# Decoder layer with softmax attention, gated linear attention and squared-ReLU MLP

A Trainium2 kernel in Tile, and a series of changes to it. Each change is traced through the code, then its result is given.

The kernel runs one layer over 544 tokens: input projections feed softmax attention and gated linear attention, an output projection follows, and then a squared-ReLU MLP in eight groups. `slot_main` emits most of the projections one weight tile at a time; their weights arrive in three rotating `raw` tiles, and each operand is split into a float32r high part and a low part, of which TensorE multiplies three of the four products. For the first seven MLP groups `down_pair` forms each 2×2 block product with seven multiplications (`STEPS`), using operands in `xop` and weight sums from `pair_preps`, and adds them into the 16 `acc` tiles. Attention and recurrence run as generators between the matmuls, `defer` moves work to later slots, and `alloc` and `rel` count SBUF slots while the kernel is built. The order of emission, with dependencies tracked per tile, orders writers against readers across the engines.

## The inputs

The reference program's inputs, by name, type and shape:

~~~text
x_prompt: float32 [1, 512, 2048]
x_sample: float32 [8, 4, 2048]
cache_k_win: float32 [1, 8, 2048, 8, 128]
cache_v_win: float32 [1, 8, 2048, 8, 128]
state_gla: float32 [1, 8, 4, 128, 256]
attn_norm_w: float32 [1, 2048]
w_in: float32 [1, 2048, 6160]
w_gk_up: float32 [1, 16, 512]
b_gk: float32 [1, 512]
gla_norm_w: float32 [1, 256]
att_out_norm_w: float32 [1, 1024]
w_out: float32 [1, 2048, 2048]
ffn_norm_w: float32 [1, 2048]
w_up: float32 [1, 2048, 8192]
w_down: float32 [1, 8192, 2048]
final_norm_w: float32 [2048]
~~~

## The kernel

This version passes the check below. Parts that the changes do not touch are left out, as marked.

~~~python
from contextlib import ExitStack
import numpy as np
import concourse.bass as bass
import concourse.tile as tile
from concourse import mybir
F32 = mybir.dt.float32
R32 = mybir.dt.float32r
U8 = mybir.dt.uint8
AF = mybir.ActivationFunctionType
OP = mybir.AluOpType
AX = mybir.AxisListType
D = 2048
NTOK = 544
SEQ = 512
HALF = 272
EPS = 1e-6
QSCALE = 128.0 ** -0.5
SLOPES = [2.0 ** -(h + 1) for h in range(8)]
VE = 4
NCH = 32
NROW = 320
NKV = 3
NSLOT = 70
DEBUG = 0
PROG = [0]
SQP = 0
NSQ = 2
LNEXP = "natural_log_exp_and_others"
TH_R = 1500
BG2 = 1
SG_R = 2.0
SG_R2 = 1.5
SG_C = 60
NG_A = 1
NG_G = 2
POOL_M = 15
TH_G = 2000
TH_S = 1000
LAG = 10000
NG = 2
NS = 2
MARKS = None
NRAW = 3
NWH = 3
NSLOT2 = 7
NSLOT3 = 9
SUMS = 15
POOL_SUB = 96
LEVELS = [64, 32, 16, 8, 4, 2, 1]
GQ, GK, GV, GG, GLR, AQ, AK, AV = 0, 512, 1024, 2048, 3072, 3088, 4112, 5136
def in_blocks():
    order = []
    for g in range(2):
        order += [("q", 4 * g + i, AQ + 128 * (4 * g + i)) for i in range(4)]
        for i in range(4):
            h = 4 * g + i
            order += [("k", h, AK + 128 * h), ("v", h, AV + 128 * h)]
    for h in range(4):
        order += [("gq", h, GQ + 128 * h), ("gk", h, GK + 128 * h)]
        order += [("gv", 2 * h + j, GV + 256 * h + 128 * j) for j in range(2)]
    order += [("gg", j, GG + 128 * j) for j in range(8)]
    return order
def width(ap):
    n = 1
    for x in ap.shape[1:]:
        n *= x
    return n
class Engine:
    def __init__(self, engine, key, clk):
        self.engine, self.key, self.clk = engine, key, clk
    def __getattr__(self, name):
        f = getattr(self.engine, name)
        def call(*a, **k):
            if self.key != "P":
                self.clk[self.key] = max(self.clk[self.key], self.clk["P"] - self.clk["lag"])
            self.clk[self.key] += self.cost(name, a, k)
            return f(*a, **k)
        return call
    def cost(self, name, a, k):
        n = width(a[1] if name == "tensor_reduce" else a[0])
        if self.key == "P":
            if name == "transpose":
                return 109
            if a[1].dtype == R32:
                return 116
            return 1.68 * n if n >= 128 else 426
        if self.key == "S":
            return 100 + 0.83 * n
# ... lines 89 to 92 left out
        if name == "reciprocal":
            return 60 + 6.3 * n
        return 65 + 1.07 * n + (65 if k.get("accum_out") is not None else 0)
def body(nc, tc, A):
    with ExitStack() as ctx:
        _body(ctx, nc, tc, A)
def _body(ctx, nc, tc, A):
    pool = ctx.enter_context(tc.tile_pool(name="sb", bufs=1))
    fixctx = ExitStack()
    fix = fixctx.enter_context(tc.tile_pool(name="fix", bufs=1, side="right"))
    psum = ctx.enter_context(tc.tile_pool(name="ps", bufs=1, space=bass.MemoryType.PSUM))
    ctx.enter_context(tc.manual_schedule())
    bank = [psum.tile([128, 512], F32, name=f"bank{i}") for i in range(8)]
    mbank = bank[:4]
    bfree = list(bank[4:])
    def balloc():
        return bfree.pop(0)
    def brel(*bs):
        bfree.extend(bs)
    kvctx = ExitStack()
    kvpool = kvctx.enter_context(tc.tile_pool(name="kv", bufs=NKV))
# ... lines 114 to 116 left out
    def alloc(dt=F32):
        cnt[0] += 1
        n = f"b{cnt[0]}"
        for free, p, tag, bufs in tiers:
            if free[0]:
                free[0] -= 1
                t = p.tile([128, NTOK], dt, name=n, tag=tag, bufs=bufs)
                home[id(t)] = (t, free)
                return t
        raise SystemExit(f"no slots at {slot[0]}")
    def rel(*ts):
        for t in ts:
            home.pop(id(t))[1][0] += 1
    def room():
        return sum(t[0][0] for t in tiers)
    def kv_done():
        kvctx.close()
        tiers.append(([NSLOT2], ctx.enter_context(tc.tile_pool(name="sb2", bufs=NSLOT2)), "blk2", NSLOT2))
    def fix_done():
        fixctx.close()
        tiers.append(([NSLOT3], ctx.enter_context(tc.tile_pool(name="sb3", bufs=NSLOT3, side="right")), "blk3", NSLOT3))
    vtok = fix.tile([128, 4, 256], F32, name="vtok")
    ktok = fix.tile([128, 4, 128], F32, name="ktok")
    AT = fix.tile([128, 4, 128], F32, name="AT")
    ST = fix.tile([128, 4, 256], F32, name="ST")
    cst = fix.tile([128, 546], F32, name="cst")
    ones = pool.tile([128, 128], F32, name="ones")
    msk = fix.tile([128, 8, 128], U8, name="msk")
    nw = pool.tile([128, 58], F32, name="nw")
    st = pool.tile([128, 64], F32, name="st")
    las = fix.tile([32, 128], F32, name="las")
    tas = fix.tile([32, 128], F32, name="tas")
    ktS = fix.tile([128, 4, 32], F32, name="ktS")
    dlS = fix.tile([128, 4, 8], F32, name="dlS")
# ... lines 151 to 156 left out
    V, S, G, P = (Engine(e, k, clk) for e, k in ((nc.vector, "V"), (nc.scalar, "S"), (nc.gpsimd, "G"), (nc.tensor, "P")))
    W = []
    order = in_blocks()
    for i in range(len(order)):
        for hf in range(2):
            W.append(A["win"][i, hf])
    n_in = len(W)
    wo_seq = [(0, 0), (1, 0), (0, 1), (1, 1)]
    for nb in range(2, 16):
        wo_seq += [(nb, 0), (nb, 1)]
    for nb, hf in wo_seq:
        W.append(A["wout"][nb, hf])
    n_mlp = len(W)
    for g in range(8):
        for nb in range(8):
            for hf in range(2):
                W.append(A["wup"][g * 8 + nb, hf])
        for nb in range(32 if g == 7 else 16):
            W.append(A["wdn"][g, nb % 16])
    preps, uidx, pdone = [], {}, [0]
    def prep_to(n):
        while pdone[0] < min(n, len(preps)):
            preps[pdone[0]]()
            pdone[0] += 1
    loaded = [0]
    def load():
        i = loaded[0]
        if i < len(W):
            raws[i] = pool.tile([128, 8, 128], F32, name=f"raw{i}", tag="raw", bufs=NRAW)
            nc.sync.dma_start(raws[i], W[i])
        loaded[0] += 1
    raws, whm, wlm = {}, {}, {}
    def split_w(key, r, eng):
        h = whm[key] = pool.tile([128, 4, 128], R32, name="wh%d_%d" % key, tag="wh", bufs=NWH)
        l = wlm[key] = pool.tile([128, 4, 128], R32, name="wl%d_%d" % key, tag="wl", bufs=NWH)
        clk["lag"] = 1e9
        S.activation(h, r, AF.Copy)
        eng.tensor_sub(l, r, h.bitcast(F32))
        clk["lag"] = 0.0
        spl[key] = clk[eng.key]
    def split_q(i, q):
        split_w((i, q), raws[i][:, 4 * q:4 * q + 4, :], G if 4 <= i < POOL_SUB and POOL_M >> (i % 2 * 2 + q) & 1 else V)
    def sum_tile():
        t = alloc()
        return t, t[:, :512].rearrange("p (c n) -> p c n", c=4)
    def pair_preps(i):
        v = {}
        def a(r, q):
            return raws[i + r][:, 4 * q:4 * q + 4, :]
        def sm(k, x, y, op):
            t, v[k] = sum_tile()
            (G if SUMS >> (k - 1) & 1 else V).tensor_tensor(v[k], x, y, op=op)
            v[-k] = t
        def take(u, k):
            split_w((i, u), v[k], V)
            rel(v[-k])
        def u0():
            split_w((i, 0), a(0, 0), V)
            sm(1, a(1, 0), a(1, 1), OP.add)
            sm(2, v[1], a(0, 0), OP.subtract)
        def u1():
            split_w((i, 1), a(0, 1), V)
            sm(4, a(0, 1), v[2], OP.subtract)
            sm(3, a(0, 0), a(1, 0), OP.subtract)
            load_to(i + NRAW + 1)
        def u6():
            split_w((i, 6), a(1, 1), V)
            load_to(i + NRAW + 2)
        return [u0, u1, lambda: take(2, 4), lambda: take(3, 1), lambda: take(4, 3), lambda: take(5, 2), u6]
    def load_to(n):
        while loaded[0] < n:
            load()
    i = 6
    while i < len(W):
        uidx[i] = len(preps)
        j = i - n_mlp
        if j >= 0 and j // 32 < 7 and j % 32 >= 16:
            preps += pair_preps(i)
            i += 2
        else:
            preps += [lambda i=i: split_q(i, 0), lambda i=i: split_q(i, 1)]
            i += 1
    def half(t, hf):
        return t[:, hf * HALF:(hf + 1) * HALF]
    def wops(i):
        return (lambda c: whm[i, c // 4][:, c % 4, :]), (lambda c: wlm[i, c // 4][:, c % 4, :])
    def mm(pb, w, x, start, stop, hs=(0, 1)):
        for hf in hs:
            r = P.matmul(pb[hf][:, :HALF], w, half(x, hf), start=start, stop=stop)
        if MARKS is not None:
            MARKS.append((slot[0], r.ins.name))
    spl = {}
    post = []
    slot = [0]
    later = []
    gens = []
    sgens = []
    def defer(n, fn):
        later.append((slot[0] + n, fn))
    def begin():
        due = [f for s, f in later if s <= slot[0]]
        later[:] = [(s, f) for s, f in later if s > slot[0]]
        for f in due:
            f()
    def step(lst, k=0):
        while k < len(lst):
            g = lst[k]
            try:
                if next(g) != "wait":
                    return True
                k += 1
            except StopIteration:
                lst.remove(g)
        return False
    def backlog():
        return max(clk["V"], clk["S"]) - clk["P"]
    def bg(n=1):
        if DEBUG:
            print("slot", slot[0], "room", room(), "bl", int(backlog()), {k: int(v / 1e3) for k, v in clk.items()}, [g.__name__ for g in gens[:3]], len(sgens), PROG)
        while clk["V"] + 1000 < clk["P"] + TH_S and step(sgens):
            pass
        n = 0
        for g in list(gens):
            if n >= NG or backlog() > TH_G:
                break
            if rdy.get(id(g), 0) > clk["P"] + TH_R:
                continue
            try:
                if next(g) != "wait":
                    n += 1
                    rdy[id(g)] = max(clk[e] for e in "VSG")
            except StopIteration:
                gens.remove(g)
    rdy = {}
    mrot = [0]
    def mpair():
        i = mrot[0]
        mrot[0] ^= 1
        return mbank[2 * i], mbank[2 * i + 1]
    def put_x(dst_h, dst_l, src, scale=None):
        if scale is None:
            S.activation(dst_h, src, AF.Copy)
            V.tensor_sub(dst_l, src, dst_h.bitcast(F32))
        else:
            S.activation(dst_h, src, AF.Copy, scale=scale)
            V.scalar_tensor_tensor(dst_l, src, scale, dst_h.bitcast(F32), op0=OP.mult, op1=OP.subtract)
    nc.scalar.preload_act_table_set(LNEXP)
    nc.sync.dma_start(nw, A["nw"])
    xraw = [alloc() for _ in range(16)]
    def xload(c):
        nc.sync.dma_start(xraw[c], A["xT"][c])
    wraw = {}
    def w0load(n, d):
        t = wraw[n, d] = alloc()
        nc.sync.dma_start(t[:, :512], A["win"][n, d // 2][:, (d % 2) * 512:(d % 2) * 512 + 512])
# ... lines 312 to 332 left out
    X = []
    sqt = [alloc() for _ in range(NSQ)]
    def xsplit(c):
        xh, xl = alloc(R32), alloc(R32)
        put_x(xh, xl, xraw[c], nw[:, c:c + 1])
        X.append((xh, xl))
    def xsquare(c):
        eng, acc = ((G, ssA), (V, ssB))[c % 2]
        sq = acc if c < 2 else sqt[c % NSQ]
        if SQP >> (c % 8) & 1:
            G.tensor_mul(sq, xraw[c], xraw[c])
        else:
            S.activation(sq, xraw[c], AF.Square)
        if c >= 2:
            eng.tensor_add(acc, acc, sq)
        rel(xraw[c])
    W0 = {}
    def w0split(n, d):
        h, l = W0[n, d] = alloc(R32), alloc(R32)
        r = wraw[n, d][:, :512]
        S.activation(h[:, :512], r, AF.Copy)
        V.tensor_sub(l[:, :512], r, h[:, :512].bitcast(F32))
        rel(wraw[n, d])
    B = {}
    r_bc = alloc()
    def rsq(dst, ps, n, t, y):
        S.activation(y, ps, AF.Ln, scale=1.0 / n, bias=st[:, 63:64])
        V.tensor_scalar(dst, ps, 1.0 / n, EPS, op0=OP.mult, op1=OP.add)
        S.activation(y, y, AF.Exp, scale=-0.5)
        V.tensor_mul(t, y, y)
        V.scalar_tensor_tensor(t, t, -0.5, dst, op0=OP.mult, op1=OP.mult)
        V.scalar_tensor_tensor(dst, t, 1.5, y, op0=OP.add, op1=OP.mult)
    def rms_r(dst, srcs, n, banks):
        t, y = alloc(), alloc()
        for hf in range(2):
            for i, s in enumerate(srcs):
                P.matmul(banks[hf][:, :HALF], ones, half(s, hf), start=i == 0, stop=i == len(srcs) - 1)
        for hf in range(2):
            rsq(half(dst, hf), banks[hf][:, :HALF], n, half(t, hf), half(y, hf))
        rel(t, y)
    KVS = {g: alloc() for g in range(2)}
    ready = {}
    def evac_in(idx, pb):
        kind, h, _ = order[idx]
        t = alloc()
        sc = QSCALE if kind in ("q", "gq") else 1.0
        for hf in range(2):
            V.scalar_tensor_tensor(half(t, hf), pb[hf][:, :HALF], sc, half(r_bc, hf), op0=OP.mult, op1=OP.mult)
        B[kind, h] = t
        ready[kind, h] = slot[0]
        if kind in ("q", "k", "v"):
            j = "qkv".index(kind)
            S.activation(KVS[h // 4][:, j * 128 + (h % 4) * 32:j * 128 + (h % 4) * 32 + 32], t[:, SEQ:], AF.Copy)
        if kind in ("k", "v"):
            dst = A["kT" if kind == "k" else "vT"][h]
            defer(1, lambda: nc.sync.dma_start(dst, t))
    def is_ready(*keys):
        return all(k in ready and ready[k] < slot[0] for k in keys)
    AO = {}
    att_done = []
    tabs = {}
    def make_tab(h):
        tabs[h] = t = alloc()
        G.tensor_scalar(t[:, :512], Dt[:, :512], SLOPES[h], None, op0=OP.mult)
        G.tensor_add(t[:, :512], t[:, :512], Ct[:, :512])
    def att_prompt(h):
        while not is_ready(("q", h), ("k", h)):
            yield "wait"
        if h not in tabs:
            make_tab(h)
        while not is_ready(("v", h)):
            yield "wait"
        q, k, v = B["q", h], B["k", h], B["v", h]
# ... lines 406 to 408 left out
        def scores(tb, b, off):
            W_ = (tb + 1) * 128
            P.matmul(b[:, off:off + W_], q[:, tb * 128:(tb + 1) * 128], k[:, :W_], start=True, stop=True)
        def zmax(tb, b, off):
            W_ = (tb + 1) * 128
            p = pt[tb] = alloc()
            V.tensor_tensor_reduce(p[:, :W_], b[:, off:off + W_], tab[:, 512 - W_:512], 1.0, -3e38, OP.add, OP.max,
                                   st[:, tb:tb + 1])
            V.tensor_scalar(st[:, 8 + tb:9 + tb], st[:, tb:tb + 1], -1.0, None, op0=OP.mult)
            S.activation(p[:, :W_], p[:, :W_], AF.Exp, bias=st[:, 8 + tb:9 + tb], accum_out=st[:, 4 + tb:5 + tb])
        def norm(tb):
            W_ = (tb + 1) * 128
            p = pt[tb]
            V.reciprocal(st[:, 12 + tb:13 + tb], st[:, 4 + tb:5 + tb])
            S.activation(p[:, :W_], p[:, :W_], AF.Copy, scale=st[:, 12 + tb:13 + tb])
        pT = {}
        def trans(tb, b, off):
            for sb in range(tb + 1):
                P.transpose(b[:, off + sb * 128:off + (sb + 1) * 128], pt[tb][:, sb * 128:(sb + 1) * 128], ident)
        while len(bfree) < 2:
            yield "wait"
# ... lines 430 to 475 left out
        b0 = balloc()
        for tb in range(4):
            for sb in range(tb + 1):
                P.matmul(b0[:, tb * 128:(tb + 1) * 128], vt[:, sb * 128:(sb + 1) * 128],
                         pt[tb][:, sb * 128:(sb + 1) * 128], start=sb == 0, stop=sb == tb)
        S.activation(ao[:, :SEQ], b0, AF.Copy)
        brel(b0)
        rel(vt, *pt.values())
        rel(v)
        att_done.append(("p", h))
        if h == 7:
            rel(Dt, Ct)
        yield
    kvn = [0]
    def kvload(ap):
        kvn[0] += 1
        t = kvpool.tile([128, VE * NROW], F32, name=f"kv{kvn[0]}", tag="kv")
        nc.sync.dma_start(t, ap)
        return t
    def att_sample():
# ... lines 496 to 499 left out
        def prefetch():
            if seq:
                pend.append(kvload(seq.pop(0)))
        for _ in range(NKV - 1):
            prefetch()
        def dot(i0, i1, acc):
            PROG[0] += 1
            V.scalar_tensor_tensor(i0, i0, 1.0, i1, op0=OP.mult, op1=OP.mult, accum_out=acc)
# ... lines 508 to 591 left out
    Y = [None] * 16
# ... lines 593 to 625 left out
    GO = {}
    GW = {}
    turn = [0]
    def gla(h):
# ... lines 630 to 679 left out
        E = {}
        def lev_a(i):
            w = LEVELS[i]
            e = E[i] = alloc()
            ev = e[:, :SEQ].rearrange("p (n u w) -> p n u w", u=2, w=w)
            bw = bb[:, :SEQ].rearrange("p (n u w) -> p n u w", u=2, w=w)
            ref = bw[:, :, 0, w - 1:w].to_broadcast([128, SEQ // (2 * w), w])
            V.tensor_sub(ev[:, :, 1, :], bw[:, :, 1, :], ref)
            V.tensor_sub(ev[:, :, 0, :], ref, bw[:, :, 0, :])
            S.activation(e[:, :SEQ], e[:, :SEQ], AF.Exp)
        def lev_b(i):
            w = LEVELS[i]
            ev = E[i][:, :SEQ].rearrange("p (n u w) -> p n u w", u=2, w=w)
            for u, s in ((1, q), (0, k)):
                sv = s[:, :SEQ].rearrange("p (n u w) -> p n u w", u=2, w=w)
                V.tensor_mul(ev[:, :, u, :], ev[:, :, u, :], sv[:, :, u, :])
        def lev_c(i):
            b = balloc()
            w = LEVELS[i] if i < 7 else 1
            for c in range(4):
                cs = slice(c * 128, (c + 1) * 128)
                if i < 7:
                    P.matmul(b[:, c * 64:(c + 1) * 64], E[i][:, cs],
                             E[i][:, cs].rearrange("p (n u w) -> p n u w", u=2, w=w)[:, :, 1, :], start=True, stop=True)
                else:
                    P.matmul(b[:, cs], k[:, cs], q[:, cs], start=True, stop=True)
            if i < 7:
                n = 64 // w
                V.copy_predicated(AT.rearrange("p c (n u w) -> p c n u w", u=2, w=w)[:, :, :, 1, :],
                                  msk[:, i, :].rearrange("p (n u w) -> p n u w", u=2, w=w)[:, None, :, 1, :]
                                  .to_broadcast([128, 4, n, w]),
                                  b[:, :256].rearrange("p (c n w) -> p c n w", c=4, w=w))
                rel(E.pop(i))
            else:
                V.copy_predicated(AT, msk[:, i:i + 1, :].to_broadcast([128, 4, 128]),
                                  b.rearrange("p (c t) -> p c t", c=4))
# ... lines 716 to 777 left out
        yield
        while not is_ready(("gv", 2 * h), ("gv", 2 * h + 1)) or len(bfree) < 2:
            yield "wait"
        vv = [B["gv", 2 * h], B["gv", 2 * h + 1]]
        bs = [balloc(), balloc()]
        for j in range(2):
            for c in range(4):
                P.transpose(bs[j][:, c * 128:(c + 1) * 128], vv[j][:, c * 128:(c + 1) * 128], ident)
            (S.activation if j else V.tensor_copy)(
                *((vtok[:, :, j * 128:(j + 1) * 128], bs[j].rearrange("p (c t) -> p c t", c=4)) +
                  ((AF.Copy,) if j else ())))
        brel(*bs)
        yield
# ... lines 791 to 814 left out
        S.activation(vs[:32, :256], b2[:32, :256], AF.Copy)
        defer(1, lambda: nc.sync.dma_start(A["vs"][h], vs[:32, :256]))
        brel(b0, b1, b2)
        rel(*s0[1:])
# ... lines 819 to 829 left out
        for c in range(1, 4):
            V.scalar_tensor_tensor(ST[:, (c + 1) % 4, :], ST[:, c, :], st[:, 32 + 4 * h + c:33 + 4 * h + c],
                                   u[c // 2][:, (c % 2) * 256:(c % 2) * 256 + 256], op0=OP.mult, op1=OP.add)
        defer(1, lambda: nc.sync.dma_start(A["gp"][h], ST[:, 0, :]))
        for j in range(2):
            V.tensor_reduce(tm[:, 32 * j:32 * j + 32],
                            b0[:, j * 128:(j + 1) * 128].rearrange("p (j t) -> p t j", j=4), axis=AX.X, op=OP.add)
            V.tensor_add(os_[j][:, SEQ:], os_[j][:, SEQ:], tm[:, 32 * j:32 * j + 32])
        brel(b0, *u)
        rel(kt, xs, *vv)
        defer(2, lambda: rel(s0[0]))
        yield
        for j in range(2):
# ... lines 843 to 866 left out
        yield
        while not is_ready(("gg", 2 * h), ("gg", 2 * h + 1)):
            yield "wait"
        for j in range(2):
# ... lines 871 to 886 left out
    def xmm(n, c):
        h, l = (w[:, c % 4 * 128:c % 4 * 128 + 128] for w in W0[n, c // 4])
        xh, xl = X[c]
        mm(pp[n], h, xh, c == 0, False)
        mm(pp[n], h, xl, False, False)
        mm(pp[n], l, xh, False, c == 15)
    b0, b1 = balloc(), balloc()
    for c in range(14):
        if c + 2 < 16:
            xsplit(c + 2)
        if c % 4 < 3 and c < 12:
            w0split(c % 4, c // 4 + 1)
        if c > 2:
# ... lines 900 to 922 left out
    for n in range(3):
        evac_in(n, pp[n])
        rel(*W0[n, 3])
    slot[0] = 6
    mt = [alloc(), alloc()]
    for i in range(2):
        nc.sync.dma_start(mt[i][:, :512].rearrange("p (a b) -> p a b", a=4), A["msk"][:, 4 * i:4 * i + 4, :])
    def mask_cast():
        for i in range(2):
            V.tensor_copy(msk[:, 4 * i:4 * i + 4, :], mt[i][:, :512].rearrange("p (a b) -> p a b", a=4))
        rel(*mt)
    defer(2, mask_cast)
    sgens.append(att_sample())
    for h in range(8):
        gens.append(att_prompt(h))
    for h in range(4):
        gens.append(gla(h))
    gens.append(att_norm())
    def glr_block():
        tl = GW["a"] = alloc()
        GW["w"] = alloc()
        t2 = alloc(R32)
        nc.sync.dma_start(GW["w"][:33, :512], A["wgk"])
        rawg = tl[:, :256]
        hl = t2[:, :512].rearrange("p (c n) -> p c n", n=32)
        nc.sync.dma_start(rawg, A["wglr"])
        rg = rawg.rearrange("p (c n) -> p c n", n=16)
        S.activation(hl[:, :, 0:16], rg, AF.Copy)
        V.tensor_sub(hl[:, :, 16:32], rg, hl[:, :, 0:16].bitcast(F32))
        return tl, t2, hl
    def slot_main(i, pb, xs_, c0, first, last, evac=None, nbg=1, hs=(0, 1)):
        begin()
        load_to(i + NRAW)
        prep_to(uidx[i] + 3)
        h, l = wops(i)
        for q in range(2):
            clk["P"] = max(clk["P"], spl[i, q])
            for c in range(4 * q, 4 * q + 4):
                xh, xl = xs_[c0 + c]
                mm(pb, h(c), xh, first and c == 0, False, hs)
                mm(pb, h(c), xl, False, False, hs)
            if post:
                post.pop(0)()
            if q or BG2:
                bg(nbg)
            for c in range(4 * q, 4 * q + 4):
                mm(pb, l(c), xs_[c0 + c][0], False, last and c == 7, hs)
            if q == 0:
                prep_to(uidx[i] + 4)
        if evac is not None:
            evac(pb)
        slot[0] += 1
    att_tail = []
    for idx in range(3, len(order)):
        kind, h, _ = order[idx]
        if idx == 22:
            gl = glr_block()
        if kind == "gq" and h == 0:
            begin()
            pb = mpair()
            for c in range(16):
                for p in range(2):
                    for hf in range(2):
                        P.matmul(pb[hf][:32, :HALF], gl[2][:, c, :], half(X[c][p], hf),
                                 start=c == 0 and p == 0, stop=c == 15 and p == 1)
            glra = GW["a"]
            for hf in range(2):
                V.tensor_mul(half(glra, hf)[:32], pb[hf][:32, :HALF], half(r_bc, hf)[:32])
            V.memset(glra[32:33], 1.0)
            ready["glr"] = slot[0]
            rel(gl[1])
        pb = (b0, b1) if idx == 3 else mpair()
        slot_main(2 * idx, pb, X, 0, True, False)
        if idx == len(order) - 1:
            for c in range(8):
                rel(*X[c])
            fin_att = True
        slot_main(2 * idx + 1, pb, X, 8, False, True, evac=lambda pb, idx=idx: evac_in(idx, pb))
        if idx == 3:
            brel(b0, b1)
# ... lines 1003 to 1005 left out
    def drain(cond, lst):
        n = 0
        while not cond():
            slot[0] += 1
            begin()
            clk["P"] = max(clk["P"], clk["V"], clk["S"])
            bg(2)
            n += 1
            assert n < 1000
        if DEBUG:
            print("drained", n)
    drain(lambda: att_fin[0], gens)
    def put_go(n):
        a, b = alloc(R32), alloc(R32)
        put_x(a, b, GO[n])
        rel(GO[n])
        Y[8 + n] = (a, b)
    X2 = [None] * 16
    xr = {}
    def xr_load(nb):
        if nb < 16:
            xr[nb] = alloc()
            nc.sync.dma_start(xr[nb], A["xT"][nb])
    ss2 = alloc()
    r2 = alloc()
    def evac_wo(nb):
        def f(pb):
            t = xr[nb]
            for hf in range(2):
                V.tensor_add(half(t, hf), pb[hf][:, :HALF], half(t, hf))
            a, b = alloc(R32), alloc(R32)
            put_x(a, b, t, nw[:, 16 + nb:17 + nb])
            X2[nb] = (a, b)
            if nb == 0:
                S.activation(ss2, t, AF.Square)
            else:
                q = alloc()
                S.activation(q, t, AF.Square)
                G.tensor_add(ss2, ss2, q)
                rel(q)
            def st_():
                nc.sync.dma_start(A["x2s"][nb], t)
                rel(t)
            defer(1, st_)
        return f
    def state_upd(hs, sv, vbs):
        for h in hs:
            for b in range(8):
                nc.sync.dma_start(sv, A["s0"][h][:, b * 256:(b + 1) * 256])
                for i, vb in enumerate(vbs):
                    r = slice(4 * b + 2 * i, 4 * b + 2 * i + 2)
                    nc.sync.dma_start(vb, A["vs"][h][r, :].rearrange("t v -> (t v)")[None, :].to_broadcast([128, 512]))
                yield
                V.tensor_scalar(sv, sv, dlS[:, h, b:b + 1], None, op0=OP.mult)
                for i in range(4):
                    V.scalar_tensor_tensor(sv, vbs[i // 2][:, i % 2 * 256:i % 2 * 256 + 256],
                                           ktS[:, h, 4 * b + i:4 * b + i + 1], sv, op0=OP.mult, op1=OP.add)
                yield
                yield
                nc.sync.dma_start(A["gs"][h][:, b * 256:(b + 1) * 256], sv)
                yield
    def flat(t):
        return t.rearrange("p a b -> p (a b)")
    def start_upd():
        gens.append(state_upd((0, 1), flat(vtok)[:, :256], (flat(ST)[:, :512], flat(ST)[:, 512:])))
        gens.append(state_upd((2, 3), flat(vtok)[:, 256:512], (flat(AT), flat(ktok))))
    xr_load(0)
    xr_load(1)
    wpb = {}
    base = n_in
    for s, (nb, hf) in enumerate(wo_seq):
        if hf == 0:
            wpb[nb] = mpair()
        if hf == 1 and nb == 0:
            drain(lambda: all(n in GO for n in range(8)), gens)
            for n in range(8):
                put_go(n)
            defer(4, start_upd)
        slot_main(base + s, wpb[nb], Y, 8 * hf, hf == 0, hf == 1, evac=evac_wo(nb) if hf else None, nbg=2)
        if hf == 1:
            xr_load(nb + 2)
# ... lines 1087 to 1091 left out
    begin()
    slot[0] += 1
    begin()
    acc = [alloc() for _ in range(16)]
    rel(GW["a"], GW["w"])
    def x2load(nb):
        nc.sync.dma_start(acc[nb], A["x2s"][nb])
    for n in range(16):
        defer(4 + n // 2, lambda n=n: x2load(n))
    b0, b1 = balloc(), balloc()
    r2done = [False]
    ah = [None] * 8
    perm = (0, 2, 4, 6, 1, 3, 5, 7)
    prev = {}
    held = []
    xop = {k: [None] * 4 for k in ("B11", "B21", "B22", "T1", "T2", "T3", "T4")}
    def new_x():
        t = alloc(R32), alloc(R32)
        held.extend(t)
        return t
    def parts(names, j, src):
        t = new_x()
        put_x(t[0], t[1], src)
        for hf, k in enumerate(names):
            xop[k][j] = (half(t[0], hf), half(t[1], hf))
    def xops(n, a):
        j = n // 2
        if n % 2 == 0:
            if j % 2 == 0:
                prev["b"] = new_x()
            h, l = (half(t, j % 2) for t in prev["b"])
            xop["B11"][j] = (h, l)
            prev["a"] = a
            post.append(lambda: put_x(h, l, half(a, 0)))
            return
        a1, a2 = prev["a"], a
        def mix():
            ta = alloc()
            V.tensor_sub(half(ta, 0), half(a1, 1), half(a1, 0))
            V.tensor_sub(half(ta, 1), half(a2, 1), half(a1, 1))
            rel(a1)
            tb = alloc()
            V.tensor_sub(half(tb, 0), half(a2, 1), half(ta, 0))
            V.tensor_sub(half(tb, 1), half(a2, 0), half(tb, 0))
            rel(a2)
            post.insert(0, lambda: (parts(("T2", "T4"), j, tb), rel(tb)))
            post.insert(0, lambda: (parts(("T1", "T3"), j, ta), rel(ta)))
        first = lambda: parts(("B21", "B22"), j, a2)
        if n == 7:
            first()
        else:
            post.append(first)
        post.append(mix)
    def evac_up(g, n):
        def f(pb):
            if not r2done[0]:
                rms_r(r2, [ss2], D, (b0, b1))
                rel(ss2)
                brel(b0, b1)
                r2done[0] = True
            t = alloc()
            for hf in range(2):
                V.scalar_tensor_tensor(half(t, hf), pb[hf][:, :HALF], 0.0, half(r2, hf), op0=OP.max, op1=OP.mult)
            S.activation(t, t, AF.Square)
            if g < 7:
                xops(n, t)
            else:
                ah[n] = (alloc(R32), alloc(R32))
                put_x(ah[n][0], ah[n][1], t)
                rel(t)
        return f
    STEPS = (("B11", ((0, 0, 1), (1, 1, 1))), ("B21", ((0, 0, 1),)), ("B22", ((0, 1, 1),)),
             ("T1", ((1, 1, 1), (1, 0, 0))), ("T3", ((1, 1, 1), (0, 1, 0))), ("T2", ((1, 1, 1),)), ("T4", ((1, 0, 1),)))
    ORD = ([(c, k) for c in range(4) for k in range(3)], [(c, k) for k in range(3) for c in range(4)])
    def down_pair(i, p):
        for u, (x, outs) in enumerate(STEPS):
            if u % 3 == 0:
                begin()
            prep_to(uidx[i] + u + 3)
            if post:
                post.pop(0)()
            clk["P"] = max(clk["P"], spl[i, u])
            b = bq.pop(0)
            ps = b[:, :HALF]
            for n, (c, k) in enumerate(ORD[p > 0]):
                w, o = ((whm, 0), (wlm, 0), (whm, 1))[k]
                r = P.matmul(ps, w[i, u][:, c, :], xop[x][c][o], start=n == 0, stop=n == 11)
                if MARKS is not None:
                    MARKS.append((slot[0], r.ins.name))
            for d, t, plus in outs:
                y = half(acc[2 * p + d], t)
                (V.tensor_add if plus else V.tensor_sub)(y, y, ps)
            bq.append(b)
        slot[0] += 1
    def to_diff(p, op):
        z = half(acc[2 * p + 1], 1)
        for y in (half(acc[2 * p], 1), half(acc[2 * p + 1], 0)):
            G.tensor_tensor(y, y, z, op=op)
    bq = list(mbank) + [bank[4], bank[5], bank[6], bank[7]]
    def evac_last(hf, nb):
        def f(pb):
            t = half(acc[nb], hf)
            V.tensor_add(t, pb[hf][:, :HALF], t)
            if nb:
                square(hf, nb - 1)
            if nb == 15:
                square(hf, nb)
        return f
    def square(hf, nb):
        t = half(acc[nb], hf)
        eng, a, q = ((V, ss3[0], sq3[0]), (G, ss3[1], sq3[1]))[nb % 2]
        a, q = half(a, hf), half(q, hf)
        if nb < 2:
            S.activation(a, t, AF.Square)
        else:
            S.activation(q, t, AF.Square)
            if nb < 15:
                eng.tensor_add(a, a, q)
        S.activation(t, t, AF.Copy, scale=nw[:, 32 + nb:33 + nb])
    r3 = r2
    def final_r(hf):
        pb = (b0, b1)[hf][:, :HALF]
        for i, a in enumerate((ss3[0], ss3[1], sq3[1])):
            P.matmul(pb, ones, half(a, hf), start=i == 0, stop=i == 2)
        rsq(half(r3, hf), pb, D, half(tt, hf), half(yy, hf))
    def final_out(hf, nb):
        t = half(acc[nb], hf)
        V.tensor_mul(t, t, half(r3, hf))
        if hf:
            out_dma(hf, nb)
        else:
            defer(1, lambda: out_dma(hf, nb))
    def out_dma(hf, nb):
        (nc.scalar if hf and nb % 2 else nc.sync).dma_start(half(A["yT"][nb], hf), half(acc[nb], hf))
    for g in range(8):
        for n in range(8):
            pb = bq.pop(0), bq.pop(0)
            slot_main(base, pb, X2, 0, True, False)
            slot_main(base + 1, pb, X2, 8, False, True, evac=evac_up(g, n))
            bq.extend(pb)
            if g == 0 and n == 4:
                drain(lambda: not gens and not sgens, gens)
                fix_done()
            base += 2
            if g in (0, 7) and n > 1:
                for p in (n - 2,) if n < 7 else (5, 6, 7):
                    to_diff(p, OP.add if g else OP.subtract)
        if g < 7:
            for p in range(8):
                down_pair(base, p)
                base += 2
            rel(*held)
            held.clear()
    b0, b1 = bq.pop(0), bq.pop(0)
    ss3, sq3 = [alloc(), alloc()], [alloc(), alloc()]
    tt, yy = alloc(), alloc()
    ah = [ah[n] for n in perm]
    for hf in range(2):
        for nb in range(16):
            pb = {hf: bq.pop(0)}
            slot_main(base, pb, ah, 0, True, True, evac=evac_last(hf, nb), hs=(hf,))
            bq.append(pb[hf])
            base += 1
        if hf == 0:
            defer(1, lambda: final_r(0))
            for nb in range(16):
                defer(3 + nb // 2, lambda nb=nb: final_out(0, nb))
    final_r(1)
    for nb in range(16):
        final_out(1, nb)
    assert base == len(W) and not later
def shape_consts():
    f = np.float32
# ... lines 1265 to 1275 left out
    a, b = s[:, None], s[None, :]
    for i, w in enumerate(LEVELS):
        msk[:, i] = (a // (2 * w) == b // (2 * w)) & (a % (2 * w) < w) & (b % (2 * w) >= w)
    msk[:, 7] = np.eye(128)
    def mult(d):
        return ((d >= 0) & (d <= 128)).astype(f) + ((d >= 0) & (d % 4 == 0) & (d <= 512)) + \
            ((d >= 0) & (d % 16 == 0) & (d <= 2048))
# ... lines 1283 to 1290 left out
def sample_dist(i):
    i = np.asarray(i)[:, None]
    j = np.arange(33, 129)[None, :]
    rec = np.arange(1920, 2048)[None, :]
    new = np.arange(4)[None, :]
    return np.concatenate([16 * j + 0 * i, 4 * j + 0 * i, 2048 + i - rec, i - new], 1)
# ... lines 1297 to 1312 left out
    def col(v):
        return v.reshape(-1, 128).T
# ... lines 1315 to 1330 left out
OUTS = {"yT": (16, 128, NTOK), "kT": (8, 128, NTOK), "vT": (8, 128, NTOK), "gp": (4, 128, 256), "gs": (4, 128, 2048)}
SCRATCH = {"x2s": (16, 128, NTOK), "vs": (4, 32, 256)}
def program(arrays):
    import concourse.bacc as _bacc
    nc = _bacc.Bacc("TRN2", target_bir_lowering=False, num_devices=1)
    A = {}
    for n, a in arrays.items():
        A[n] = nc.dram_tensor(n, a.shape, mybir.dt.from_np(a.dtype), kind="ExternalInput").ap()
    for n, s in OUTS.items():
        A[n] = nc.dram_tensor(n, s, F32, kind="ExternalOutput").ap()
    for n, s in SCRATCH.items():
        A[n] = nc.dram_tensor(n, s, F32, kind="Internal").ap()
# ... lines 1343 to 1345 left out
def finish(r):
    y = r["yT"].reshape(D, NTOK).T
    k = r["kT"].transpose(2, 0, 1)
    v = r["vT"].transpose(2, 0, 1)
    gs = r["gs"].reshape(4, 128, 8, 256).transpose(2, 0, 1, 3)
    ca = np.ascontiguousarray
    return (ca(y[:SEQ])[None], ca(y[SEQ:]).reshape(8, 4, D), ca(k[:SEQ])[None, None], ca(v[:SEQ])[None, None],
            ca(r["gp"])[None, None], ca(k[SEQ:]).reshape(1, 8, 4, 8, 128), ca(v[SEQ:]).reshape(1, 8, 4, 8, 128),
            ca(gs)[None])
def kernel(**inputs):
    from concourse.bass_utils import run_bass_kernel_spmd as _run
    arrays = prep(**{n: np.asarray(a) for n, a in inputs.items()})
    nc = program(arrays)
    r = _run(nc, [arrays], core_ids=[0])
    return finish(r.results[0])
~~~

## The check

Each version is built for the chip and then run in the instruction-level simulator with its race detector on. The run must end, and the outputs must be finite and agree with the reference within bounds. A version can fail by a data race (a PSUM bank conflict among them), a semaphore race, a deadlock, NaN or inf, wrong values, a read of memory that it has not written, or a refusal by the build. The simulator fills memory that was never written with NaN and refuses most reads of bytes that still belong to an earlier tile. Tile gives a tile its slot at its first write; tiles of one tag take their slots in the order in which the code first writes them, while other ready work may be reordered; a deadlock over slots is found when the kernel is built.

## Change 1, to the kernel above

~~~diff
--- before.py
+++ after.py
@@ -43,7 +43,7 @@
 NRAW = 3
 NWH = 3
 NSLOT2 = 7
-NSLOT3 = 9
+NSLOT3 = 7
 SUMS = 15
 POOL_SUB = 96
 LEVELS = [64, 32, 16, 8, 4, 2, 1]
@@ -1134,8 +1134,9 @@
             V.tensor_sub(half(tb, 0), half(a2, 1), half(ta, 0))
             V.tensor_sub(half(tb, 1), half(a2, 0), half(tb, 0))
             rel(a2)
+            parts(("T1", "T3"), j, ta)
+            rel(ta)
             post.insert(0, lambda: (parts(("T2", "T4"), j, tb), rel(tb)))
-            post.insert(0, lambda: (parts(("T1", "T3"), j, ta), rel(ta)))
         first = lambda: parts(("B21", "B22"), j, a2)
         if n == 7:
             first()
@@ -1162,7 +1163,6 @@
         return f
     STEPS = (("B11", ((0, 0, 1), (1, 1, 1))), ("B21", ((0, 0, 1),)), ("B22", ((0, 1, 1),)),
              ("T1", ((1, 1, 1), (1, 0, 0))), ("T3", ((1, 1, 1), (0, 1, 0))), ("T2", ((1, 1, 1),)), ("T4", ((1, 0, 1),)))
-    ORD = ([(c, k) for c in range(4) for k in range(3)], [(c, k) for k in range(3) for c in range(4)])
     def down_pair(i, p):
         for u, (x, outs) in enumerate(STEPS):
             if u % 3 == 0:
@@ -1173,7 +1173,7 @@
             clk["P"] = max(clk["P"], spl[i, u])
             b = bq.pop(0)
             ps = b[:, :HALF]
-            for n, (c, k) in enumerate(ORD[p > 0]):
+            for n, (k, c) in enumerate((k, c) for k in range(3) for c in range(4)):
                 w, o = ((whm, 0), (wlm, 0), (whm, 1))[k]
                 r = P.matmul(ps, w[i, u][:, c, :], xop[x][c][o], start=n == 0, stop=n == 11)
                 if MARKS is not None:
~~~

The change cuts `NSLOT3` to 7, calls `parts(("T1", "T3"), j, ta)` inside `mix` instead of queueing it in `post`, and drops `ORD` so every pair runs its matmuls `k`-major. Two things are to be checked: whether `alloc` finds a free slot at every call with the smaller `blk3` tier, and whether every `xop` entry is written before `down_pair` reads it.

With every tier open, the constants give 70 + 7 + 7 = 84 slots. `X2` keeps 32, `acc` 16, `r2` 1, and by `n` = 7 `held` has 22, together 71. `a1`, `a2`, the pair from `first()` and four sums from `u0` and `u1` make 79. At `u` = 0 `take(2, 4)` frees one, `ta` and `tb` replace `a1` and `a2`, and the `T1` pair reaches 80. All 28 operands with four sums make 81, so `alloc` always finds a slot.

After an odd `n` below 7 the queue needs three pops: `first`, `mix` and the inserted `T2` work. The next block makes four. At `n` = 7 `first()` runs at once, and the last `B11` entry was popped during that block. `down_pair` pops `mix` at `u` = 0, which writes `T1` and `T3`, and the `T2` and `T4` work at `u` = 1. `STEPS` reads them at `u` = 3, 4, 5 and 6, so each write is emitted before its read. The `k`-major loop keeps `start` on `n` = 0 and `stop` on `n` = 11.

Verdict: it passes the check.

Result: the version passed the check.

## Change 2, on top of change 1

~~~diff
--- before.py
+++ after.py
@@ -246,7 +246,6 @@
         if MARKS is not None:
             MARKS.append((slot[0], r.ins.name))
     spl = {}
-    post = []
     slot = [0]
     later = []
     gens = []
@@ -961,8 +960,6 @@
                 xh, xl = xs_[c0 + c]
                 mm(pb, h(c), xh, first and c == 0, False, hs)
                 mm(pb, h(c), xl, False, False, hs)
-            if post:
-                post.pop(0)()
             if q or BG2:
                 bg(nbg)
             for c in range(4 * q, 4 * q + 4):
@@ -1120,29 +1117,24 @@
             if j % 2 == 0:
                 prev["b"] = new_x()
             h, l = (half(t, j % 2) for t in prev["b"])
+            put_x(h, l, half(a, 0))
             xop["B11"][j] = (h, l)
             prev["a"] = a
-            post.append(lambda: put_x(h, l, half(a, 0)))
             return
         a1, a2 = prev["a"], a
-        def mix():
-            ta = alloc()
-            V.tensor_sub(half(ta, 0), half(a1, 1), half(a1, 0))
-            V.tensor_sub(half(ta, 1), half(a2, 1), half(a1, 1))
-            rel(a1)
-            tb = alloc()
-            V.tensor_sub(half(tb, 0), half(a2, 1), half(ta, 0))
-            V.tensor_sub(half(tb, 1), half(a2, 0), half(tb, 0))
-            rel(a2)
-            parts(("T1", "T3"), j, ta)
-            rel(ta)
-            post.insert(0, lambda: (parts(("T2", "T4"), j, tb), rel(tb)))
-        first = lambda: parts(("B21", "B22"), j, a2)
-        if n == 7:
-            first()
-        else:
-            post.append(first)
-        post.append(mix)
+        parts(("B21", "B22"), j, a2)
+        ta = alloc()
+        V.tensor_sub(half(ta, 0), half(a1, 1), half(a1, 0))
+        V.tensor_sub(half(ta, 1), half(a2, 1), half(a1, 1))
+        rel(a1)
+        tb = alloc()
+        V.tensor_sub(half(tb, 0), half(a2, 1), half(ta, 0))
+        V.tensor_sub(half(tb, 1), half(a2, 0), half(tb, 0))
+        rel(a2)
+        parts(("T1", "T3"), j, ta)
+        rel(ta)
+        parts(("T2", "T4"), j, tb)
+        rel(tb)
     def evac_up(g, n):
         def f(pb):
             if not r2done[0]:
@@ -1168,16 +1160,14 @@
             if u % 3 == 0:
                 begin()
             prep_to(uidx[i] + u + 3)
-            if post:
-                post.pop(0)()
             clk["P"] = max(clk["P"], spl[i, u])
             b = bq.pop(0)
             ps = b[:, :HALF]
-            for n, (k, c) in enumerate((k, c) for k in range(3) for c in range(4)):
-                w, o = ((whm, 0), (wlm, 0), (whm, 1))[k]
-                r = P.matmul(ps, w[i, u][:, c, :], xop[x][c][o], start=n == 0, stop=n == 11)
-                if MARKS is not None:
-                    MARKS.append((slot[0], r.ins.name))
+            for k, (w, o) in enumerate(((whm, 0), (wlm, 0), (whm, 1))):
+                for c in range(4):
+                    r = P.matmul(ps, w[i, u][:, c, :], xop[x][c][o], start=k == c == 0, stop=k == 2 and c == 3)
+                    if MARKS is not None:
+                        MARKS.append((slot[0], r.ins.name))
             for d, t, plus in outs:
                 y = half(acc[2 * p + d], t)
                 (V.tensor_add if plus else V.tensor_sub)(y, y, ps)
@@ -1233,8 +1223,8 @@
                 drain(lambda: not gens and not sgens, gens)
                 fix_done()
             base += 2
-            if g in (0, 7) and n > 1:
-                for p in (n - 2,) if n < 7 else (5, 6, 7):
+            if g in (0, 7) and n > 0:
+                for p in (n - 1,) if n < 7 else (6, 7):
                     to_diff(p, OP.add if g else OP.subtract)
         if g < 7:
             for p in range(8):
~~~

The change removes the `post` queue, so `xops` emits its operand work at once, rewrites the matmul loop of `down_pair` as two nested loops, and calls `to_diff` one block earlier. Two things are to be checked: whether the tiles that `xops` now allocates together fit the free slots, and whether `x2load` has been issued for both `acc` tiles of a pair before `to_diff` reads them.

With every tier open there are 70 + 7 + 7 = 84 slots. Before `evac_up` runs for `n` = 7, `X2`, `acc`, `r2` and 22 tiles of `held` make 71, and four weight sums make 75. `a1`, `a2`, the three operand pairs, `ta` and `tb`, less what `rel` returns between them, peak at 82. The tiles fit.

Let s be the slot at which `defer(4 + n // 2, lambda n=n: x2load(n))` is called. Both loads of pair `p` are due at s + 4 + p. Block `n` of group 0 makes two `slot_main` calls, whose `begin()` run at s + 2n and s + 2n + 1. After `n` = 1 the last `begin()` was at s + 3, so no load of pair 0 has been emitted.

At that point `(n - 1,)` already selects pair 0, and `to_diff` emits its subtraction. GpSimd reads `half(acc[0], 1)` and `half(acc[1], 1)`, which no earlier instruction has written, in slots whose bytes come from earlier tiles. The loads follow at s + 4 and would overwrite the difference too.

Verdict: it reads memory that it has not written, or goes out of bounds.

Result: the version read memory that it had not written, or went out of bounds.

~~~text
RuntimeError: Attempt to read data for sbuf tensor b415_10849 (id: 1177) accessed memory that's potentially conflicting with
  - b321_8209 (line 123, 
~~~

## Change 3, to the kernel above

~~~diff
--- before.py
+++ after.py
@@ -1162,7 +1162,6 @@
         return f
     STEPS = (("B11", ((0, 0, 1), (1, 1, 1))), ("B21", ((0, 0, 1),)), ("B22", ((0, 1, 1),)),
              ("T1", ((1, 1, 1), (1, 0, 0))), ("T3", ((1, 1, 1), (0, 1, 0))), ("T2", ((1, 1, 1),)), ("T4", ((1, 0, 1),)))
-    ORD = ([(c, k) for c in range(4) for k in range(3)], [(c, k) for k in range(3) for c in range(4)])
     def down_pair(i, p):
         for u, (x, outs) in enumerate(STEPS):
             if u % 3 == 0:
@@ -1173,11 +1172,11 @@
             clk["P"] = max(clk["P"], spl[i, u])
             b = bq.pop(0)
             ps = b[:, :HALF]
-            for n, (c, k) in enumerate(ORD[p > 0]):
-                w, o = ((whm, 0), (wlm, 0), (whm, 1))[k]
-                r = P.matmul(ps, w[i, u][:, c, :], xop[x][c][o], start=n == 0, stop=n == 11)
-                if MARKS is not None:
-                    MARKS.append((slot[0], r.ins.name))
+            for k, (w, o) in enumerate(((whm, 0), (wlm, 0), (whm, 1))):
+                for c in range(4):
+                    r = P.matmul(ps, w[i, u][:, c, :], xop[x][c][o], start=k == c == 0, stop=k == 2 and c == 3)
+                    if MARKS is not None:
+                        MARKS.append((slot[0], r.ins.name))
             for d, t, plus in outs:
                 y = half(acc[2 * p + d], t)
                 (V.tensor_add if plus else V.tensor_sub)(y, y, ps)
~~~

The change removes `ORD` and writes the matmuls of `down_pair` as two nested loops, with `k` outside and `c` inside for every pair, the first included. Two things are to be checked: whether `start` and `stop` mark exactly the first and last of the twelve matmuls of each group, and whether all four entries of `xop[x]` are written before the first pair's step reads them.

`start=k == c == 0` is true only for `k` = 0 and `c` = 0, and `stop=k == 2 and c == 3` only for the last of 3 × 4 matmuls. All twelve write `ps`, 272 fp32 columns of one bank that `bq.pop(0)` has taken out of the rotation. The Trainium skill's page "PSUM — Partial Sum Buffer" states that a group's first matmul clears the bank's bits and overwrites, and that those after it accumulate. The three `(w, o)` pairs are unchanged, so each group sums the same twelve products.

The fourth matmul reads entry 3. For `B11` its `put_x` is queued at `n` = 6 and popped in block 7; for `B21` and `B22`, `n` = 7 calls `first()` at once. `post` then holds only `mix`, popped at `u` = 0; its two insertions go out at `u` = 1 and 2, while `STEPS` reads `T1`, `T3`, `T2` and `T4` at `u` = 3 to 6. Entries 0 to 2 need at most four pops, which the following block supplies. Every write is emitted before its read.

Verdict: it passes the check.

Result: the version passed the check.

## Change 4, on top of change 3

~~~diff
--- before.py
+++ after.py
@@ -43,7 +43,7 @@
 NRAW = 3
 NWH = 3
 NSLOT2 = 7
-NSLOT3 = 9
+NSLOT3 = 7
 SUMS = 15
 POOL_SUB = 96
 LEVELS = [64, 32, 16, 8, 4, 2, 1]
@@ -246,7 +246,6 @@
         if MARKS is not None:
             MARKS.append((slot[0], r.ins.name))
     spl = {}
-    post = []
     slot = [0]
     later = []
     gens = []
@@ -961,8 +960,6 @@
                 xh, xl = xs_[c0 + c]
                 mm(pb, h(c), xh, first and c == 0, False, hs)
                 mm(pb, h(c), xl, False, False, hs)
-            if post:
-                post.pop(0)()
             if q or BG2:
                 bg(nbg)
             for c in range(4 * q, 4 * q + 4):
@@ -1120,28 +1117,24 @@
             if j % 2 == 0:
                 prev["b"] = new_x()
             h, l = (half(t, j % 2) for t in prev["b"])
+            put_x(h, l, half(a, 0))
             xop["B11"][j] = (h, l)
             prev["a"] = a
-            post.append(lambda: put_x(h, l, half(a, 0)))
             return
         a1, a2 = prev["a"], a
-        def mix():
-            ta = alloc()
-            V.tensor_sub(half(ta, 0), half(a1, 1), half(a1, 0))
-            V.tensor_sub(half(ta, 1), half(a2, 1), half(a1, 1))
-            rel(a1)
-            tb = alloc()
-            V.tensor_sub(half(tb, 0), half(a2, 1), half(ta, 0))
-            V.tensor_sub(half(tb, 1), half(a2, 0), half(tb, 0))
-            rel(a2)
-            post.insert(0, lambda: (parts(("T2", "T4"), j, tb), rel(tb)))
-            post.insert(0, lambda: (parts(("T1", "T3"), j, ta), rel(ta)))
-        first = lambda: parts(("B21", "B22"), j, a2)
-        if n == 7:
-            first()
-        else:
-            post.append(first)
-        post.append(mix)
+        parts(("B21", "B22"), j, a2)
+        ta = alloc()
+        V.tensor_sub(half(ta, 0), half(a1, 1), half(a1, 0))
+        V.tensor_sub(half(ta, 1), half(a2, 1), half(a1, 1))
+        rel(a1)
+        tb = alloc()
+        V.tensor_sub(half(tb, 0), half(a2, 1), half(ta, 0))
+        V.tensor_sub(half(tb, 1), half(a2, 0), half(tb, 0))
+        rel(a2)
+        parts(("T1", "T3"), j, ta)
+        rel(ta)
+        parts(("T2", "T4"), j, tb)
+        rel(tb)
     def evac_up(g, n):
         def f(pb):
             if not r2done[0]:
@@ -1167,8 +1160,6 @@
             if u % 3 == 0:
                 begin()
             prep_to(uidx[i] + u + 3)
-            if post:
-                post.pop(0)()
             clk["P"] = max(clk["P"], spl[i, u])
             b = bq.pop(0)
             ps = b[:, :HALF]
@@ -1232,9 +1223,6 @@
                 drain(lambda: not gens and not sgens, gens)
                 fix_done()
             base += 2
-            if g in (0, 7) and n > 1:
-                for p in (n - 2,) if n < 7 else (5, 6, 7):
-                    to_diff(p, OP.add if g else OP.subtract)
         if g < 7:
             for p in range(8):
                 down_pair(base, p)
~~~

The change cuts `NSLOT3` to 7, removes the `post` queue so that `xops` emits its operand work at once, and drops both sets of `to_diff` calls. Two things are to be checked: whether `alloc` finds a free slot at every call in `xops`, and whether the sums that `STEPS` adds into the four halves of each `acc` pair are the outputs themselves when `evac_last` reads them.

With every tier open there are 70 + 7 + 7 = 84 slots. `X2`, `acc`, `r2` and 22 tiles of `held` make 71 before `n` = 7 is evacuated, and four weight sums make 75. The tiles of `xops`, less what `rel` returns between them, peak at 82. `alloc` finds a slot every time.

`STEPS` gives half 1 of `acc[2 * p]` the product of `B22` minus that of `T3`. Write aij for the weight block `a(i, j)`, and B12 for half 1 of `a1`. `T3` is B22 − B12, sum 3 is a00 − a10, and sum 4 is a01 + a00 − a10 − a11. The two products expand to (a00·B12 + a01·B22) − (a10·B12 + a11·B22). The first bracket is the wanted output; the second is the output of half 1 of `acc[2 * p + 1]`. `T4` minus `T1`, in half 0 of the odd tile, likewise lacks that same output.

Both halves therefore gather differences over groups 0 to 6. No remaining line adds the other half back: `evac_last` adds only group 7's products, and `yT` is written from these values.

Verdict: it gives wrong values.

Result: the version gave wrong values.

~~~text
output 0 (1, 512, 2048): relative error 5.757e-01 (under 2e-2 is asked for); farthest at (0, 172, 205): -19.918601989746094 for 1.8499102592468262
output 1 (8, 4, 2048): relative error 5.609e-01 (under 2e-2 is asked for); farthest at (0, 2, 278): -12.125362396240234 for 6.014037609100342
output 2 (1, 1, 512, 8, 128): relative error 4.484e-07 (under 2e-2 is asked for); farthest at (0, 0, 110, 3, 125): 11.297101974487305 for 11.297115325927734
output 3 (1, 1, 512, 8, 128): relative error 4.493e-07 (under 2e-2 is asked for); farthest at (0, 0, 129, 0, 70): 9.876494407653809 for 9.876506805419922
output 4 (1, 1, 4, 128, 256): relative error 2.463e-06 (under 2e-2 is asked for); farthest at (0, 0, 1, 108, 174): 160.948974609375 for 160.95037841796875
[cut]
~~~

## Change 5, on top of change 3

~~~diff
--- before.py
+++ after.py
@@ -43,7 +43,7 @@
 NRAW = 3
 NWH = 3
 NSLOT2 = 7
-NSLOT3 = 9
+NSLOT3 = 7
 SUMS = 15
 POOL_SUB = 96
 LEVELS = [64, 32, 16, 8, 4, 2, 1]
@@ -213,16 +213,18 @@
         def u0():
             split_w((i, 0), a(0, 0), V)
             sm(1, a(1, 0), a(1, 1), OP.add)
+        def u1():
             sm(2, v[1], a(0, 0), OP.subtract)
-        def u1():
             split_w((i, 1), a(0, 1), V)
+            sm(3, a(0, 0), a(1, 0), OP.subtract)
+        def u2():
             sm(4, a(0, 1), v[2], OP.subtract)
-            sm(3, a(0, 0), a(1, 0), OP.subtract)
+            take(2, 2)
             load_to(i + NRAW + 1)
-        def u6():
-            split_w((i, 6), a(1, 1), V)
+        def u5():
+            split_w((i, 5), a(1, 1), V)
             load_to(i + NRAW + 2)
-        return [u0, u1, lambda: take(2, 4), lambda: take(3, 1), lambda: take(4, 3), lambda: take(5, 2), u6]
+        return [u0, u1, u2, lambda: take(3, 3), lambda: take(4, 1), u5, lambda: take(6, 4)]
     def load_to(n):
         while loaded[0] < n:
             load()
@@ -246,7 +248,6 @@
         if MARKS is not None:
             MARKS.append((slot[0], r.ins.name))
     spl = {}
-    post = []
     slot = [0]
     later = []
     gens = []
@@ -961,8 +962,6 @@
                 xh, xl = xs_[c0 + c]
                 mm(pb, h(c), xh, first and c == 0, False, hs)
                 mm(pb, h(c), xl, False, False, hs)
-            if post:
-                post.pop(0)()
             if q or BG2:
                 bg(nbg)
             for c in range(4 * q, 4 * q + 4):
@@ -1120,28 +1119,24 @@
             if j % 2 == 0:
                 prev["b"] = new_x()
             h, l = (half(t, j % 2) for t in prev["b"])
+            put_x(h, l, half(a, 0))
             xop["B11"][j] = (h, l)
             prev["a"] = a
-            post.append(lambda: put_x(h, l, half(a, 0)))
             return
         a1, a2 = prev["a"], a
-        def mix():
-            ta = alloc()
-            V.tensor_sub(half(ta, 0), half(a1, 1), half(a1, 0))
-            V.tensor_sub(half(ta, 1), half(a2, 1), half(a1, 1))
-            rel(a1)
-            tb = alloc()
-            V.tensor_sub(half(tb, 0), half(a2, 1), half(ta, 0))
-            V.tensor_sub(half(tb, 1), half(a2, 0), half(tb, 0))
-            rel(a2)
-            post.insert(0, lambda: (parts(("T2", "T4"), j, tb), rel(tb)))
-            post.insert(0, lambda: (parts(("T1", "T3"), j, ta), rel(ta)))
-        first = lambda: parts(("B21", "B22"), j, a2)
-        if n == 7:
-            first()
-        else:
-            post.append(first)
-        post.append(mix)
+        parts(("B21", "B22"), j, a2)
+        ta = alloc()
+        V.tensor_sub(half(ta, 0), half(a1, 1), half(a1, 0))
+        V.tensor_sub(half(ta, 1), half(a2, 1), half(a1, 1))
+        rel(a1)
+        tb = alloc()
+        V.tensor_sub(half(tb, 0), half(a2, 1), half(ta, 0))
+        V.tensor_sub(half(tb, 1), half(a2, 0), half(tb, 0))
+        rel(a2)
+        parts(("T1", "T3"), j, ta)
+        rel(ta)
+        parts(("T2", "T4"), j, tb)
+        rel(tb)
     def evac_up(g, n):
         def f(pb):
             if not r2done[0]:
@@ -1167,8 +1162,6 @@
             if u % 3 == 0:
                 begin()
             prep_to(uidx[i] + u + 3)
-            if post:
-                post.pop(0)()
             clk["P"] = max(clk["P"], spl[i, u])
             b = bq.pop(0)
             ps = b[:, :HALF]
~~~

The change cuts `NSLOT3` to 7, removes the `post` queue so that `xops` works at once, and reorders the splits and sums in `pair_preps`. Two things are to be checked: whether each `raws` tile has had its last read emitted before `load_to` reuses its slot, and whether the weight block split under each index `u` is the one that `STEPS[u]` multiplies.

`u0` and `u1` read `a(0, 0)` and `a(1, 0)` for the split and sums 1 to 3. `a(0, 1)` is read last by sum 4 in `u2`, ahead of `load_to(i + NRAW + 1)`, which emits the load of raw tile `i` + 3 into the slot of tile `i`. `a(1, 1)` is read last in `u5`, ahead of `load_to(i + NRAW + 2)`. With `NRAW` = 3 no tile is reloaded too early.

The list now splits, under `u` = 0 to 6: `a(0, 0)`, `a(0, 1)`, sum 2, sum 3, sum 1, `a(1, 1)`, sum 4. `down_pair` multiplies `w[i, u]` by the operand at position `u` of `STEPS`, which stays `B11`, `B21`, `B22`, `T1`, `T3`, `T2`, `T4`.

Half 1 of `acc[2 * p]` collects `B22` and `T3`, and `to_diff` later adds `B11`, `T1`, `T3` and `T2` from half 1 of the odd tile. Their weights are now sum 2, sum 1, `a(0, 0)`, sum 3 and `a(1, 1)`. None contains `a(0, 1)`, which apart from its own split at `u` = 1 only sum 4 carries, yet this output needs `a(0, 1)` times `B22`. `yT` comes out of mismatched products.

Verdict: it gives wrong values.

Result: the version gave wrong values.

~~~text
output 0 (1, 512, 2048): relative error 1.267e+00 (under 2e-2 is asked for); farthest at (0, 261, 1021): 23.394105911254883 for -21.83485221862793
output 1 (8, 4, 2048): relative error 1.295e+00 (under 2e-2 is asked for); farthest at (5, 0, 482): 20.266088485717773 for -13.859390258789062
output 2 (1, 1, 512, 8, 128): relative error 4.484e-07 (under 2e-2 is asked for); farthest at (0, 0, 110, 3, 125): 11.297101974487305 for 11.297115325927734
output 3 (1, 1, 512, 8, 128): relative error 4.493e-07 (under 2e-2 is asked for); farthest at (0, 0, 129, 0, 70): 9.876494407653809 for 9.876506805419922
output 4 (1, 1, 4, 128, 256): relative error 2.463e-06 (under 2e-2 is asked for); farthest at (0, 0, 1, 108, 174): 160.948974609375 for 160.95037841796875
[cut]
~~~
